# A change to a kernel

A Trainium2 kernel in raw Bass. Each change is traced through the code before it is run; then its result is given, and at the end why.

## The inputs

From the reference program:

~~~python
D_MODEL = 1024
BATCH = 1
SEQ = 1024
DEPTH = 1
DEC_BATCH = 8
DEC_SEQ = 4
PAST_LEN = 8192
PAGE_SIZE = 128
D_A = D_MODEL // 2
H_A = 4
DK = D_A // H_A
DV = D_A // H_A
D_B = D_MODEL - D_A
POOL_WINDOWS = (2, 4, 8, 16)
POOL_GROUP = D_B // len(POOL_WINDOWS)
POOL_HIST = max(POOL_WINDOWS) - 1
D_MIX = D_A + D_B
D_IN = 4 * D_A + D_B
CHUNK = 64
N_EXPERTS = 32
TOP_K = 4
D_FF = 1024
SWIGLU_LIMIT = 7.0
SWIGLU_ALPHA = 1.702
EPS = 1e-6
kernel_name = "hymba_hgrn2_pool_moe_adaln_step"
_drawn_inputs = setup_inputs
def setup_inputs(seed: int = 0) -> dict:
    key = jax.random.key(seed)
    ks = jax.random.split(key, 24)
    f32 = jnp.float32
    nrm = lambda k, shp, s: jax.random.normal(k, shp, f32) * s
    return {
        "x_prompt": nrm(ks[0], (BATCH, SEQ, D_MODEL), 1.0),
        "x_sample": nrm(ks[1], (DEC_BATCH, DEC_SEQ, D_MODEL), 1.0),
        "state_hgrn": nrm(ks[2], (DEPTH, DEC_BATCH, H_A, DK, DV), 0.5),
        "state_pool": nrm(ks[3], (DEPTH, DEC_BATCH, POOL_HIST, D_B), 1.0),
        "c_prompt": nrm(ks[4], (BATCH, D_MODEL), 1.0),
        "c_sample": nrm(ks[5], (DEC_BATCH, D_MODEL), 1.0),
        "w_ada": nrm(ks[6], (DEPTH, D_MODEL, 6 * D_MODEL), 0.5 * D_MODEL ** -0.5),
        "b_ada": nrm(ks[7], (DEPTH, 6 * D_MODEL), 0.02),
        "norm1": 1.0 + nrm(ks[8], (DEPTH, D_MODEL), 0.02),
        "norm2": 1.0 + nrm(ks[9], (DEPTH, D_MODEL), 0.02),
        "w_in": nrm(ks[10], (DEPTH, D_MODEL, D_IN), D_MODEL ** -0.5),
        "lower_bounds": nrm(ks[11], (DEPTH + 1, D_A), 0.5),
        "hgrn_norm": 1.0 + nrm(ks[12], (DEPTH, H_A, DV), 0.02),
        "w_pool": nrm(ks[13], (DEPTH, len(POOL_WINDOWS), POOL_GROUP, POOL_GROUP), POOL_GROUP ** -0.5),
        "pool_scale": 1.0 + nrm(ks[14], (DEPTH, D_B), 0.1),
        "w_out": nrm(ks[15], (DEPTH, D_MIX, D_MODEL), D_MIX ** -0.5),
        "w_router": nrm(ks[16], (DEPTH, D_MODEL, N_EXPERTS), D_MODEL ** -0.5),
        "b_router": nrm(ks[17], (DEPTH, N_EXPERTS), 0.01),
        "w_gu": nrm(ks[18], (DEPTH, N_EXPERTS, D_MODEL, 2 * D_FF), D_MODEL ** -0.5),
        "b_gu": nrm(ks[19], (DEPTH, N_EXPERTS, 2 * D_FF), 0.02),
        "w_down": nrm(ks[20], (DEPTH, N_EXPERTS, D_FF, D_MODEL), D_FF ** -0.5),
        "b_down": nrm(ks[21], (DEPTH, N_EXPERTS, D_MODEL), 0.02),
        "final_norm": 1.0 + nrm(ks[22], (D_MODEL,), 0.02),
    }
def setup_inputs(seed=0):
    import zlib
    import numpy as np
    out = dict(_drawn_inputs(seed))
    spreads = {}
    factors = {'norm1': 3.156,
     'norm2': 3.0,
     'hgrn_norm': 5.531,
     'b_router': 20.056,
     'b_gu': 8.0,
     'b_down': 42.403,
     'final_norm': 7.897}
    for name, (base, spread) in spreads.items():
        noise = np.random.default_rng([zlib.crc32(name.encode()), seed]).standard_normal(out[name].shape)
        drawn = base * np.exp(spread * noise) if base else spread * noise
        out[name] = __import__('jax').numpy.asarray(drawn.astype(out[name].dtype))
    for name, factor in factors.items():
        out[name] = (out[name] * factor).astype(out[name].dtype)
    return out
~~~

## The kernel

This version passes the check below. Parts that the changes do not touch are left out, as marked.

~~~python
# ... lines 1 to 3 stand in the diff
F32 = mybir.dt.float32
F32R = mybir.dt.float32r
BF16 = mybir.dt.bfloat16
I32 = mybir.dt.int32
U32 = mybir.dt.uint32
ALU = mybir.AluOpType
ACT = mybir.ActivationFunctionType
AX = mybir.AxisListType.X
P = 128
D = 1024
KT = D // P
H = 4
HW = H * P
D_IN = 4 * HW + HW
WINDOWS = (2, 4, 8, 16)
HIST = max(WINDOWS) - 1
NTOK = 1024
NB, TS = 8, 4
NS = NB * TS
TILES = NTOK // P
NT = NTOK + NS
NC = 1 + NB
MODS = 6
SH1, SC1, G1, SH2, SC2, G2 = range(MODS)
E = 32
TOPK = 4
FF = 1024
# ... lines 31 to 36 stand in the diff
TAIL = max(TAILS)
PARTS = 3
REGION = 12 * ITEM
SLOTS = E * REGION
GROUP, BLOCK = 6, 36
ITEMS = -(-(E + NT * TOPK // ITEM) // BLOCK) * BLOCK
ROWS = NT + P
IDLE = 1 + len(TAILS)
BLOCKS = (1, 2, 4, 8, 16, 32, 64)
BLOCKS_S = (1, 2)
CHUNKS = TILES // 2
USLOTS = 3
STEPS = 12
AHEAD_ADA = ((0, 7), (1, 3), (1, 7), (2, 3))
AHEAD_MOD = ((1, 1), (1, 5), (2, 1), (2, 5))
TILE_ADA = (0, 1, 4, 6)
TILE_MOD = (2, 3, 5, 6)
# ... lines 54 to 65 left out
def mixing(nc, a, scratch, out, keep):
    s = Signals(nc, "mix")
    with ExitStack() as ctx:
        def sb(name, shape, dt=F32):
            return ctx.enter_context(nc.sbuf_tensor(name, shape, dt))
# ... lines 71 to 105 left out
        sm = sb("sm", [P, 16])
# ... lines 107 to 143 left out
        S = sb("S", [P, HW])
# ... lines 145 to 171 left out
        c9, sig = x1buf[0:NC, :], hTf[0:NC, :]
# ... lines 173 to 222 left out
        def _(sp):
# ... lines 224 to 265 left out
            sp.wait_ge(s["list_out"], 16 * (SLOTS // P // P + PARTS))
# ... lines 267 to 289 left out
            sp.sem_inc(s["ready"], 1)
# ... lines 291 to 301 left out
            def store_h2(t):
# ... lines 303 to 305 left out
                sp.sem_inc(s["met"], 1)
# ... lines 307 to 325 left out
            for r in range(0, ROWS, P):
                n = min(P, ROWS - r)
                sp.dma_start(scratch["acc"][r:r + n, :].rearrange("p (w c) -> p w c", c=P),
                             small[0:n, :].unsqueeze(1).broadcast_to([n, KT, P])).then_inc(s["zero_out"], 16)
# ... lines 330 to 398 left out
        def _(pe):
# ... lines 400 to 412 left out
            def transpose_h(n, T):
                for half, bank in enumerate(turn_ps(n)):
# ... lines 415 to 419 left out
                    for c in range(4):
                        kt = half * 4 + c
                        src, eye = (xs[n % 2], ident) if T == P else (xs_in, ident[NS:2 * NS, NS:2 * NS])
                        last = pe.transpose(bank[:, c * T:(c + 1) * T], src[:, kt * P:(kt + 1) * P], eye[:, :])
# ... lines 424 to 448 left out
            def rows(bank, w, src, name):
# ... lines 450 to 542 left out
            def project_out_sample(t):
                pe.wait_ge(s["oT"], t + 1)
                pe.wait_ge(s["pool_y"], t + 1)
                W = D // H
                for kt in range(KT):
                    for g in range(H):
                        last = pe.matmul(L0[g * NS:(g + 1) * NS, 0:W], sample["mixT"][:, kt * NS:(kt + 1) * NS], w_out[:, kt, g * W:(g + 1) * W],
# ... lines 550 to 569 left out
            def tile(t, back):
# ... lines 571 to 588 left out
                rows(X2, w_i, hT, "i_mm")
# ... lines 590 to 596 left out
                rows(X3, w_g, hT, "g_mm")
# ... lines 598 to 602 left out
            for kt in range(KT):
                last = pe.transpose(T1[:, kt * NC:(kt + 1) * NC], sig[:, kt * P:(kt + 1) * P], ident[0:NC, 0:NC])
# ... lines 605 to 642 left out
            rows(X2, w_i, x, "i_mm")
            pe.wait_ge(s["vx"], 1)
            pe.wait_ge(s["w_g_in"], 16)
            rows(X3, w_g, x, "g_mm")
# ... lines 647 to 736 left out
        def _(act):
# ... lines 738 to 743 left out
            def norm(src, T, col, done, tag, waste, ss, rs):
                act.activation(waste, src, ACT.Square, accum_out=ss[0:T, col:col + 1]).then_inc(s["ss" + tag], 1)
                act.wait_ge(s["ss" + tag], done)
                act.activation(rs[0:T, col:col + 1], ss[0:T, col:col + 1], ACT.Sqrt, scale=1.0 / D, bias=eps[0:T, :]).then_inc(s["root" + tag], 1)
# ... lines 748 to 750 left out
            def norm_in_sample():
                act.wait_ge(s["rows_n"], 16 * (2 + NB))
                quarter = slice(NS, 2 * NS)
                act.activation(junk[quarter, :], xs_in, ACT.Square, accum_out=ss[quarter, 1:2]).then_inc(s["ss1"], 1)
                act.wait_ge(s["ss1"], TILES + 1)
                act.activation(rs[quarter, 1:2], ss[quarter, 1:2], ACT.Sqrt, scale=1.0 / D, bias=eps[quarter, :]).then_inc(s["root1"], 1)
            def split_weights(panel, units=range(KT // 2)):
# ... lines 758 to 760 left out
                for u in units:
                    act.activation(fq[:, panel, 0, 2 * u:2 * u + 2, :], raw[:, 2 * u:2 * u + 2, :], ACT.Copy).then_inc(s["fq_hi"], 1)
# ... lines 763 to 765 left out
            def high_part(n, T):
# ... lines 767 to 772 left out
                for half, bank in enumerate(turn_ps(n)):
                    act.wait_ge(s["hT_ps"], 2 * n + half + 1)
                    act.activation(dst[:, half * 4:half * 4 + 4, 0, at:at + T], bank[:, 0:4 * T].rearrange("p (k t) -> p k t", k=4), ACT.Copy).then_inc(s["h_hi"], 1)
            def high_raw(n, T):
                if n:
                    act.wait_ge(s["hT_out"], 16 * n)
                for half, bank in enumerate(turn_ps(n)):
                    act.wait_ge(s["h_lo"], 2 * n + half + 1)
                    act.activation(hTf[:, half * 4 * T:(half + 1) * 4 * T], bank[:, 0:4 * T], ACT.Copy).then_inc(s["h_raw"], 1)
            def gate_fq(n):
# ... lines 783 to 786 left out
                act.activation(ust[:, n % USLOTS, 0:N], u_ps[n % 4][:, 0:N], ACT.Sigmoid).then_inc(s["u_sg"], 1)
# ... lines 788 to 806 left out
            def keep_v(t):
                act.wait_ge(s["v_mm"], t + 1)
                act.wait_ge(s["carried"], t + 1)
                act.activation(vx[:, :, HIST:HIST + P], X3[:, :].rearrange("p (h t) -> p h t", h=H), ACT.Copy).then_inc(s["vx"], 1)
            def keep_row():
                act.wait_ge(s["sam_mm"], 1)
                act.activation(sample["row0"], X2[:, 0:P], ACT.Copy).then_inc(s["row_s"], 1)
            def keep_v_sample(t):
                act.wait_ge(s["v_mm"], t + 1)
                act.activation(vxs[:, :, :, HIST:HIST + TS], X2[:, 0:H * NS].rearrange("p (h b t) -> p h b t", h=H, b=NB), ACT.Copy)
                act.activation(vtc, X2[:, 0:H * NS], ACT.Copy).then_inc(s["vtc"], 1)
            def keep_hist():
                act.wait_ge(s["hist_ps"], 1)
                act.activation(vxs[:, :, :, 0:HIST], X3[:, 0:H * NB * HIST].rearrange("p (h b t) -> p h b t", h=H, b=NB), ACT.Copy).then_inc(s["vx"], 1)
            def keep_i_sample():
                act.wait_ge(s["sam_mm"], 2)
                for m in range(H):
                    last = act.activation(sample["v"][0:NS, m * P:(m + 1) * P], X3[m * NS:(m + 1) * NS, 0:P], ACT.Copy)
                last.then_inc(s["v"], 1)
            def gate_g_sample():
                act.wait_ge(s["sam_mm"], 3)
                for m in range(H):
                    last = act.activation(sample["gs"][0:NS, m * P:(m + 1) * P], T1[m * NS:(m + 1) * NS, 0:P], ACT.Sigmoid)
                last.then_inc(s["sgg"], 1)
            def keep_i(t):
                act.wait_ge(s["i_mm"], t + 1)
                act.activation(v[:, :], X2[:, :], ACT.Copy).then_inc(s["v"], 1)
            def gate_g(t):
                act.wait_ge(s["g_mm"], t + 1)
                act.activation(gs[:, :], X3[:, :], ACT.Sigmoid).then_inc(s["sgg"], 1)
            def k_rows(t, T, bank):
                act.wait_ge(s["kT_ps"], t + 1)
                act.activation(of(T)["kT"][0:T, :], bank[0:T, :], ACT.Copy).then_inc(s["kT"], 1)
            def norm_o(t, T):
# ... lines 841 to 846 left out
                act.activation(rs[0:T, 2:2 + H], ss[0:T, 2:2 + H], ACT.Sqrt, scale=1.0 / P, bias=eps[0:T, :]).then_inc(s["rooto"], 1)
            def o_cols(t, T):
                act.wait_ge(s["oT_ps"], t + 1)
                act.activation(of(T)["mixT"][:, 0:H * T], T0[:, 0:H * T], ACT.Copy).then_inc(s["oT"], 1)
            def soften(t, T):
                act.wait_ge(s["nmax"], t + 1)
                act.activation(sm[0:T, 1:5], top[0:T, 0:TOPK], ACT.Exp, bias=sm[0:T, 0:1], accum_out=sm[0:T, 5:6]).then_inc(s["etop"], 1)
# ... lines 854 to 859 left out
            def h2_low(t, T):
                act.wait_ge(s["h2T_ps"], 2 * t + 1)
                act.activation(h2T[:, 0:4 * T], T0[:, 0:4 * T], ACT.Copy).then_inc(s["h2T_lo"], 1)
# ... lines 863 to 895 left out
            act.activation(sig, c9, ACT.Sigmoid).then_inc(s["c_sig"], 1)
            act.wait_ge(s["cols"], 2)
            act.activation(lb[:, :], lbd[:, :], ACT.Sigmoid).then_inc(s["c_sig"], 1)
# ... lines 899 to 903 left out
            for p in range(2, EARLY):
                store_mod(p)
                act.wait_ge(s["spread"], p + 1)
                act.activation(add1[:, (p - 2) * 512:(p - 1) * 512], ada_ps[p][:, :], ACT.Copy).then_inc(s["add1"], 1)
# ... lines 908 to 968 left out
            act.activation(row_p[:, :], X2[:, :], ACT.Copy).then_inc(s["vrow"], 1)
            act.wait_ge(s["vrow_ps"], 2)
            act.activation(row_s, X0[0:NS, :], ACT.Copy).then_inc(s["vrow"], 1)
# ... lines 972 to 983 left out
        def _(dve):
# ... lines 985 to 999 left out
            def norm_in(n, T):
                col = 6 + n % 2
                invert(rs, T, col, 1, "1", n + 1)
                for half in range(2):
                    cut = slice(half * 512, (half + 1) * 512)
# ... lines 1005 to 1011 left out
            def norm_in_sample():
# ... lines 1013 to 1018 left out
                for half in range(2):
                    cut = slice(half * 512, (half + 1) * 512)
# ... lines 1021 to 1023 left out
            def split_weights(panel, units=range(KT // 2)):
                raw = (w_v, w_i)[panel]
                for u in units:
                    dve.wait_ge(s["fq_hi"], panel * 4 + u + 1)
                    cut = slice(2 * u, 2 * u + 2)
                    dve.tensor_tensor(fq[:, panel, 1, cut, :], raw[:, cut, :], fq[:, panel, 0, cut, :].bitcast(F32), ALU.subtract).then_inc(s["fq_lo"], 1)
            def low(n, T):
                dst, at = part_of(n, T)
                for half, bank in enumerate(turn_ps(n)):
                    dve.wait_ge(s["h_hi"], 2 * n + half + 1)
                    cut = slice(half * 4, half * 4 + 4)
# ... lines 1035 to 1054 left out
            def take(t, T, i):
# ... lines 1056 to 1059 left out
                dve.sem_inc(s["met"], 1)
                mask = ident if i == 0 else masks[i - 1]
                dve.copy_predicated(of(T)["A"][0:T, 0:n].rearrange("p (h t) -> p h t", h=H),
                                    mask[0:T, 0:T].bitcast(I32).unsqueeze(1).broadcast_to([T, H, T]),
# ... lines 1064 to 1109 left out
            def residual(t, j):
# ... lines 1111 to 1114 left out
                cut = slice(j * 512, (j + 1) * 512)
# ... lines 1116 to 1125 left out
            def residual_sample():
                W = D // H
                dve.wait_ge(s["out_mm"], 2 * TILES + 2)
                for g in range(H):
                    cut = slice(g % 2 * W, g % 2 * W + W)
                    dve.tensor_tensor(h2_s[:, g // 2, cut], L0[g * NS:(g + 1) * NS, 0:W], gate1_s[:, g // 2, cut], ALU.mult).then_inc(s["half"], 1)
# ... lines 1132 to 1144 left out
            def add_state(j):
                dve.wait_ge(s["S_dec"], j + 1)
                dve.wait_ge(s["S_s_mm"], j + 1)
                rows = S0[:, j, :, :].rearrange("p h v -> p (h v)")
                dve.tensor_tensor(rows, rows, state_ps[j][:, :], ALU.add).then_inc(s["S_s"], 1)
            def norm_out(t, T):
                invert(rs, T, 1, 1, "2", t + 1)
                for half in range(2):
                    cut = slice(half * 512, (half + 1) * 512)
# ... lines 1154 to 1162 left out
            def choose(t, T):
                done = t * STEPS
                dve.wait_ge(s["lg"], t + 1)
                dve.sem_inc(s["met"], 1)
                dve.max(top[0:T, :], lg[0:T, :]).then_inc(s["rt"], 1)
                dve.wait_ge(s["rt"], done + 1)
                dve.tensor_scalar(sm[0:T, 0:1], top[0:T, 0:1], -1.0, None, ALU.mult).then_inc(s["nmax"], 1)
# ... lines 1170 to 1178 left out
            def weigh(t, T):
                done = t * STEPS
                dve.wait_ge(s["etop"], t + 1)
                dve.reciprocal(sm[0:T, 6:7], sm[0:T, 5:6]).then_inc(s["rt"], 1)
                dve.wait_ge(s["rt"], done + 5)
                dve.tensor_scalar(sm[0:T, 8:12], sm[0:T, 1:5], sm[0:T, 6:7], None, ALU.mult).then_inc(s["rt"], 1)
                dve.wait_ge(s["rt"], done + 6)
                for c in range(TOPK):
                    last = dve.tensor_scalar(hotp[0:T, c * E:(c + 1) * E], iota_e[0:T, :], topf[0:T, c:c + 1], sm[0:T, 8 + c:9 + c], ALU.is_equal, ALU.mult)
# ... lines 1188 to 1191 left out
                dve.wait_ge(s["rt"], done + 8)
                dve.tensor_copy(pd, pos[0:T, :].unsqueeze(1)).then_inc(s["rt"], 1)
            def place(t, T, bank):
                done = t * STEPS
                dve.wait_ge(s["rank_mm"], t + 1)
                dve.wait_ge(s["rt"], done + 9)
                dve.tensor_tensor(pos[0:T, :], bank[0:T, 0:E], slot0[0:T, :], ALU.add).then_inc(s["rt"], 1)
                dve.wait_ge(s["rt"], done + 10)
                dve.tensor_tensor(hot[0:T, :].rearrange("p (c e) -> p c e", c=TOPK), hot[0:T, :].rearrange("p (c e) -> p c e", c=TOPK),
                                  pos[0:T, :].unsqueeze(1).broadcast_to([T, TOPK, E]), ALU.mult).then_inc(s["rt"], 1)
                dve.tensor_tensor(slot0[:, :], slot0[:, :], bank[:, E:2 * E], ALU.add).then_inc(s["rank_used"], 1)
                dve.wait_ge(s["rt"], done + 11)
                dve.tensor_reduce(slotf[0:T, :], hot[0:T, :].rearrange("p (c e) -> p c e", c=TOPK), AX, ALU.add).then_inc(s["rt"], 1)
                dve.wait_ge(s["rt"], done + 12)
                if T == P:
                    dve.wait_ge(s["slotc_free"], t + 1)
# ... lines 1208 to 1214 stand in the diff
                    logits(t - 2, P)
                between = {}
                if back == 2:
                    between[3] = (lambda: choose(t - 2, P),)
                if back:
                    between[5] = (lambda: residual(t - 1, 0),)
                levels(t, between)
                if back:
                    residual(t - 1, 1)
                carry_state(t)
                norm_o(t, P)
                pool_scaled(t, P)
                decays(t + 1, P, P)
                for i in range(PRE):
                    border(t + 1, P, i, BLOCKS[i])
                if first_tile(t):
# ... lines 1231 to 1241 left out
            dve.sem_inc(s["h2_out"], 16)
            dve.sem_inc(s["slotc_free"], 1)
# ... lines 1244 to 1250 left out
            dve.tensor_tensor(sig, sig, c9, ALU.mult).then_inc(s["c_silu"], 1)
# ... lines 1252 to 1263 left out
            for half in range(2):
                cut = slice(half * 512, (half + 1) * 512)
# ... lines 1266 to 1395 left out
            dve.tensor_scalar(ic[0:M, 10:11], ic[0:M, 5:6], float(ITEM + TAILS[0]), None, ALU.is_gt)
            dve.tensor_scalar(ic[0:M, 9:10], ic[0:M, 5:6], float(ITEM + TAIL), float(len(TAILS)), ALU.is_gt, ALU.mult).then_inc(s["im0"], 1)
# ... lines 1398 to 1407 left out
        def _(pool):
# ... lines 1409 to 1421 left out
            def keys(t, T):
# ... lines 1423 to 1426 left out
                pool.sem_inc(s["met"], 1)
# ... lines 1428 to 1438 left out
            def windows(t, T, nb, src):
# ... lines 1440 to 1446 left out
                for g, w in enumerate(WINDOWS):
# ... lines 1448 to 1455 left out
                    pool.sem_inc(s["met"], 1)
                    d_out = wd[:, g * T:(g + 1) * T].rearrange("p (b t) -> p b t", b=nb)
                    full = dst[:, 0, :, nw - tt:nw]
                    if first_tile(t):
                        pool.tensor_tensor(d_out[:, :, 0:RAMP], full[:, :, 0:RAMP], icnt[:, g, :].unsqueeze(1), ALU.mult)
# ... lines 1461 to 1466 left out
            def carry(t):
                pool.wait_ge(s["pool_d"], t + 1)
                pool.sem_inc(s["met"], 1)
# ... lines 1470 to 1473 left out
            def list_slots(t, T):
                pool.wait_ge(s["slotc"], t + 1)
                pool.sem_inc(s["met"], 1)
                slots, line = (slotc, entry) if T == P else (slotc_s, entry_s)
                for c in range(TOPK):
                    pool.indirect_dma_start(scratch["slots"][:, :], bass.IndirectOffsetOnAxis(ap=slots[0:T, c:c + 1], axis=0),
                                            line[0:T, c, :], None).then_inc(s["listed"], 16)
            def listed(t):
                pool.wait_ge(s["listed"], 64 * t + 64)
                pool.sem_inc(s["slotc_free"], 1)
# ... lines 1484 to 1494 left out
            def tile(t, back):
# ... lines 1496 to 1500 left out
                windows(t + 1, P, 1, vx[:, :, :].unsqueeze(2))
# ... lines 1502 to 1565 left out
            for j, part in enumerate(bias_parts):
# ... lines 1567 to 1569 left out
                if j < PARTS - 1:
# ... lines 1571 to 1590 left out
            pool.wait_ge(s["list_out"], 16 * (SLOTS // P // P + PARTS))
# ... lines 1592 to 1594 left out
            pool.sem_inc(s["carried"], 1)
# ... lines 1596 to 1598 left out
            windows(0, P, 1, vx[:, :, :].unsqueeze(2))
# ... lines 1600 to 1643 left out
def experts(nc, a, scratch, out, keep):
    s = Signals(nc, "moe")
    GU, GRAINS, RING = 2 * KT, 3 * KT, 8
# ... lines 1647 to 1650 left out
    with ExitStack() as ctx:
        def sb(name, shape, dt=F32):
            return ctx.enter_context(nc.sbuf_tensor(name, shape, dt))
# ... lines 1654 to 1656 left out
        hi = [sb(f"hi{j}", [P, 2, 512], F32R) for j in range(RING)]
        lo = [sb(f"lo{j}", [P, 2, 512], F32R) for j in range(RING)]
        table = sb("table", [1, (ITEMS + 2) * 3], I32)
        identm = keep["ident"]
        bgu = sb("bgu", [P, 2 * FF], BF16)
        eye = sb("eye", [P, E])
        sel = sb("sel", [P, P], BF16)
        idx, idx_u = keep["idx"], keep["idx_u"]
        spark = sb("spark", [1, 2])
        nxt = sb("nxt", [P, 3], I32)
        now = sb("now", [P, 3], I32)
        idx_t = sb("idx_t", [P, 3], I32)
        nxt_t = sb("nxt_t", [P, 3], I32)
        nxt_u = sb("nxt_u", [P, 3], I32)
        now_u = sb("now_u", [P, 3], I32)
        now_t = sb("now_t", [P, 3], I32)
        xg_t = sb("xg_t", [TAIL, D])
# ... lines 1674 to 1681 stand in the diff
        act_t = act1[:, 512:1024]
        pg = [[ps(f"pg{u}{b}") for b in range(2)] for u in range(2)]
        py = [ps("py0"), ps("py1")]
        pt = [ps("pt0"), ps("pt1")]
        block = ctx.enter_context(nc.Block())
        gu_view = a["w_gu"][0].rearrange("e (k p) n -> e k p n", p=P)
        dn_view = a["w_down"][0].rearrange("e (k p) n -> e p k n", p=P)
        ALL = TILES + 1
        tiles = [(t, NS if t == TILES else P) for t in range(ALL)]
        pdense = keep["pdense"]
        late = [raw[c][:, half, :] for c in range(RING // 2, KT + DN) for half in range(2)]
        early = [raw[c][:, half, :] for c in range(RING // 2) for half in range(2)]
        x1 = late[0:ALL]
        gate2, fnorm, gate2_s, bdown = late[ALL], late[ALL + 1], late[ALL + 2], late[ALL + 3]
        bdown_g = early[7]
        acc = late[ALL + 4:] + early
        FIRST = len(late) - ALL - 4
        STACK = 3 * E
# ... lines 1700 to 1702 left out
        sq = pair
        ppT = [pg[0][1], pg[1][1], pg[0][0]]
        z = [py, pg[0], pg[1], pt]
# ... lines 1706 to 1720 left out
        def per_class(eng, body, head=None, foot=None):
# ... lines 1722 to 1727 left out
            def split(i, cls):
                with eng.If(cls < 1):
                    body(i, 0)
                with eng.Else():
                    with eng.If(cls < 2):
                        body(i, TAILS[0])
                    with eng.Else():
                        body(i, TAILS[1])
            rounds(eng, choose)
        def chunk(q):
            return ORDER[q][0] if q < GU else KT + (q - GU) // 2
        def part(T, u):
            return slice(None) if T == TAILS[0] else u
        def per_group(T):
            return T * FF // P
        def aT_t(T):
            return xs_t[:, 0:KT * T].rearrange("p (c t) -> p c t", t=P)
        def grain(q):
            if q < GU:
                return raw[chunk(q)][:, :, ORDER[q][1] * 512:(ORDER[q][1] + 1) * 512]
            return raw[chunk(q)][:, q % 2, :].rearrange("p (u n) -> p u n", u=2)
        def wait_used(eng, i, q):
            if q < GRAINS - 1:
                eng.wait_ge(s["used"], i * (GRAINS - 1) + q + 1)
            else:
                eng.wait_ge(s["y_mm1"], i + 1)
        @block.sync
        def _(sp):
            sp.dma_start(table[:, :], scratch["table"].rearrange("i c -> (i c)").unsqueeze(0)).then_inc(s["table"], 16)
            sp.dma_start(bgu[0:PARTS * E, :], scratch["bias"]).then_inc(s["b_in"], 16)
            for c in range(KT):
                sp.sem_inc(s[f"raw{c}"], 16)
# ... lines 1760 to 1770 left out
            def wait_freed(i, c):
                if c < KT:
                    wait_used(sp, i, FREED[c] - 1)
                else:
                    wait_used(sp, i, GU + 2 * (c - KT) + 1)
# ... lines 1776 to 1790 left out
            def rows_of(k):
# ... lines 1792 to 1794 left out
                elif k == ALL:
                    sp.dma_start(gate2, scratch["mod"][0:1, G2 * D:].broadcast_to([P, D])).then_inc(s["rows"], 16)
                elif k == ALL + 1:
                    sp.dma_start(fnorm, a["final_norm"].unsqueeze(0).broadcast_to([P, D])).then_inc(s["rows"], 16)
# ... lines 1799 to 1818 left out
        def _(pool):
            def load_slots(item):
                first = field(pool, item, 2, SLOTS - ITEM - TAIL)
                pool.dma_start(idx[:, :], scratch["slots"][bass.ds(first, P), :]).then_inc(s["idx"], 16)
                for T, rows in zip(TAILS, (idx_t, idx_u)):
                    for g in range(P // T):
                        pool.dma_start(rows[g * T:(g + 1) * T, :], scratch["slots"][bass.ds(first + P, T), :]).then_inc(s["idx"], 16)
            def gather(item):
                pool.wait_ge(s["idx"], item * 112)
                pool.sem_inc(s["met"], 1)
# ... lines 1829 to 1833 left out
            def rotate(item):
                pool.wait_ge(s["xg"], item * 16 + 16)
                pool.wait_ge(s["xg_t"], item * 16 + 16)
                pool.sem_inc(s["met"], 1)
# ... lines 1838 to 1845 left out
            for g in range(P // TAILS[0]):
                pool.dma_start(idx_t[g * TAILS[0]:(g + 1) * TAILS[0], :], scratch["slots"][P:P + TAILS[0], :]).then_inc(s["first_idx_t"], 16)
            pool.dma_start(now[:, :], scratch["slots"][0:P, :]).then_inc(s["y_out"], 32)
            pool.wait_ge(s["table"], 16)
            pool.wait_ge(s["first_idx_t"], 16 * (P // TAILS[0]))
            rotate(0)
            def head(i):
# ... lines 1853 to 1855 left out
                pool.sem_inc(s["met"], 1)
                pool.tensor_copy(now[:, :], nxt[:, :])
                pool.tensor_copy(now_t[:, :], nxt_t[:, :])
                pool.tensor_copy(now_u[:, :], nxt_u[:, :]).then_inc(s["now"], 1)
                pool.wait_ge(s["now"], i + 1)
                pool.wait_ge(s["xt_ps"], i + 1)
                pool.sem_inc(s["met"], 1)
                gather_tail()
                rotate(i + 1)
            def scatter(i, tail, done, ends):
                if tail:
                    pool.wait_ge(s["y_t"], i + 2)
                    pool.sem_inc(s["met"], 1)
                    pool.indirect_dma_start(scratch["acc"][:, :], bass.IndirectOffsetOnAxis(ap=now_u[0:tail, 1:2], axis=0),
                                            pair[0:tail, :], None, compute_op=ALU.add).then_inc(s[done], 16)
                pool.wait_ge(s["y0"], i + 2)
                pool.wait_ge(s["y1"], i + 2)
                pool.sem_inc(s["met"], 1)
                pool.indirect_dma_start(scratch["acc"][:, :], bass.IndirectOffsetOnAxis(ap=now[:, 1:2], axis=0),
                                        y[:, :], None, compute_op=ALU.add).then_inc(s[done], 16 if tail else 32)
                if ends:
                    pool.wait_ge(s["idx"], i * 112 + 224)
                    pool.sem_inc(s["met"], 1)
            def item(i, tail):
                with pool.If(field(pool, i + 1, 0, IDLE) < IDLE):
                    scatter(i, tail, "y_out", False)
                with pool.Else():
                    scatter(i, tail, "last", True)
            per_class(pool, item, head)
            pool.wait_ge(s["rows"], 32)
            for t, T in tiles[:TILES]:
                pool.wait_ge(s[f"acc{t}"], 16)
                pool.tensor_tensor(acc[t][0:T, :], acc[t][0:T, :], gate2[0:T, :], ALU.mult).then_inc(s["gated"], 1)
        @block.tensor
        def _(pe):
            def transpose_rows(item, half, bank=pt[1]):
                if half == 0:
                    pe.wait_ge(s["xg"], item * 16 + 16)
                elif bank is pt[1]:
                    pe.wait_ge(s["xlo"], item * 2 + 1)
                for c in range(4):
# ... lines 1897 to 1903 stand in the diff
            def down_hi(kt, n):
                q = GU + kt
                pe.matmul(py[n][:, :], aT[:, kt, 0, :], hi[q % RING][:, n, :], start=(kt == 0), stop=False)
                pe.matmul(py[n][:, :], aT[:, kt, 0, :], lo[q % RING][:, n, :], start=False, stop=False)
            def down_lo(kt, n):
                return pe.matmul(py[n][:, :], aT[:, kt, 1, :], hi[(GU + kt) % RING][:, n, :], start=False, stop=(kt == KT - 1))
            def tail_rows(i, T):
                pe.wait_ge(s["xg_t"], i * 16 + 16)
                pe.sem_inc(s["met"], 1)
                for kt in range(KT):
                    last = pe.transpose(pt[0][:, kt * T:(kt + 1) * T], xg_t[0:T, kt * P:(kt + 1) * P], identm[0:T, 0:T])
                last.then_inc(s["xt_ps"], 1)
            def tail_bias(T):
                W = per_group(T)
                for u in range(W // 256):
                    for g in range(P // T):
                        pe.matmul(py[u][g * T:(g + 1) * T, :], sel[:, 0:T],
                                  bgu[:, :].rearrange("e (u n) -> e u n", u=2)[:, part(T, u), g * W:(g + 1) * W], start=True, stop=False)
            def tail_up(kt, T):
                W = per_group(T)
                for u in range(W // 256):
                    for g in range(P // T):
                        last = pe.matmul(py[u][g * T:(g + 1) * T, :], xs_t[:, kt * T:(kt + 1) * T], raw[kt][:, part(T, u), g * W:(g + 1) * W],
                                         start=False, stop=(kt == KT - 1))
                return last
            def tail_act(i, T):
                pe.wait_ge(s["act_t"], i + 1)
                for c in range(per_group(T) // P):
                    last = pe.transpose(pg[0][0][:, c * P:(c + 1) * P], act_t[:, c * P:(c + 1) * P], identm[:, :])
                last.then_inc(s["aTt_ps"], 1)
            def tail_down(kt, T):
                W = per_group(T)
                g, c = kt // (W // P), kt % (W // P)
                for n in range(P // T):
                    last = pe.matmul(pg[1][0][n * T:(n + 1) * T, 0:W], aT_t(T)[:, c, g * T:(g + 1) * T],
                                     raw[KT + kt // 2][:, kt % 2, n * W:(n + 1) * W], start=(kt == 0), stop=(kt == KT - 1))
                return last
            def down_tail(i, first, T):
                for c in range(2):
                    pe.wait_ge(s[f"raw{KT + first // 2 + c}"], i * 16 + 16)
                for k in range(4):
                    last = tail_down(first + k, T)
                return last
            HEAD, FOOT = 4, 4
            def bias(i, b):
                if b == 0:
# ... lines 1950 to 1956 stand in the diff
                kt, b = ORDER[q]
                pe.wait_ge(s["lo"], i * GRAINS + q + 1)
                wh, wl = hi[q % RING], lo[q % RING]
                for u in range(2):
                    pe.matmul(pg[u][b][:, :], xs[:, kt, 0, :], wh[:, u, :], start=False, stop=False)
                    pe.matmul(pg[u][b][:, :], xs[:, kt, 0, :], wl[:, u, :], start=False, stop=False)
                for u in range(2):
                    last = pe.matmul(pg[u][b][:, :], xs[:, kt, 1, :], wh[:, u, :], start=False, stop=(kt == KT - 1))
                last.then_inc(s["used"], 1)
            def down_grain(i, kt):
                pe.wait_ge(s["lo"], i * GRAINS + GU + kt + 1)
                for n in range(2):
                    down_hi(kt, n)
                if kt % 4 == 0:
                    pe.wait_ge(s["alo"], i * 2 + kt // 4 + 1)
                for n in range(2):
# ... lines 1973 to 1979 left out
            def item(i, tail):
                if tail:
                    tail_rows(i, tail)
                else:
                    for name in ("xt_ps", "gt_mm", "aTt_ps", "yt_mm"):
                        pe.sem_inc(s[name], 1)
                for q in range(HEAD, GU):
                    if tail and q in TAILED:
                        pe.wait_ge(s["lo"], i * GRAINS + q + 1)
                    if tail and q == min(TAILED):
                        pe.wait_ge(s["xt"], i + 1)
                        pe.wait_ge(s["y0"], i + 1)
                        pe.wait_ge(s["y1"], i + 1)
                        pe.sem_inc(s["met"], 1)
                        tail_bias(tail)
                    if tail:
                        for k in TAILED.get(q, ()):
                            last = tail_up(k, tail)
                        if q == GU - 5:
                            last.then_inc(s["gt_mm"], 1)
                    up_grain(i, q)
                transpose_act(i, 0)
                if tail:
                    tail_act(i, tail)
                transpose_rows(i + 1, 0)
                pe.wait_ge(s["aT"], i * 2 + 1)
                pe.wait_ge(s["y0"], i + 1)
                pe.wait_ge(s["y1"], i + 1)
                for kt in range(FOOT):
# ... lines 2009 to 2012 left out
                    if tail and kt == 0:
                        pe.wait_ge(s["aT_t"], i + 1)
                        down_tail(i, 0, tail)
                    down_grain(i, kt)
                pe.wait_ge(s["aT"], i * 2 + 2)
                if tail:
                    down_tail(i, FOOT, tail).then_inc(s["yt_mm"], 1)
# ... lines 2020 to 2030 left out
            def run_in(count):
                for k in range(count):
                    pe.matmul(pg[k % 2][1][:, 0:P], identm[:, :], identm[:, :], start=True, stop=True)
# ... lines 2034 to 2069 left out
                    last = pe.matmul(z[t % 4][c][0:T, :], left, right, start=(t == TILES), stop=True)
                last.then_inc(s["bias"], 1)
            residual_rows(*tiles[0])
            for t in range(1, TILES):
                residual_rows(*tiles[t])
                bias_rows(*tiles[t - 1])
            bias_rows(*tiles[TILES - 1])
            pe.wait_ge(s["sum"], TILES - 3)
            bias_rows(*tiles[TILES])
        @block.scalar
        def _(act):
            def split_hi(i, q):
                act.wait_ge(s[f"raw{chunk(q % GRAINS)}"], (i + q // GRAINS) * 16 + 16)
                if q >= RING:
                    wait_used(act, i, q - RING)
                act.activation(hi[q % RING][:, :, :], grain(q % GRAINS), ACT.Copy).then_inc(s["hi"], 1)
            def rows_hi(item, half, bank=pt[1]):
# ... lines 2087 to 2110 stand in the diff
                act_cols(i, 0)
                if tail:
                    act.wait_ge(s["aTt_ps"], i + 1)
                    act.activation(aT_t(tail), pg[0][0][:, 0:per_group(tail)].rearrange("p (c t) -> p c t", t=P), ACT.Copy).then_inc(s["aT_t"], 1)
                squash(i, 1)
                rows_hi(i + 1, 0)
                split_hi(i, GU + 5)
                split_hi(i, GU + 6)
                act_cols(i, 1)
                rows_hi(i + 1, 1)
                split_hi(i, GU + 7)
# ... lines 2122 to 2137 stand in the diff
            act.sem_inc(s["y0"], 1)
            act.sem_inc(s["y_t"], 1)
            for q in range(5):
                split_hi(0, q)
            for half in range(2):
                rows_hi(0, half, pt[1 - half])
            for q in range(5, RING):
                split_hi(0, q)
            act.wait_ge(s["table"], 16)
            per_class(act, item)
            act.activation(spark[:, 1:2], spark[:, 0:1], ACT.Sqrt).then_inc(s["act_end"], 1)
            act.wait_ge(s["dve_end"], 1)
            for j in range(3):
                act.wait_ge(s["pT_ps"], j + 1)
                n, rows = (4 * P, STACK) if j < 2 else (NS, E)
                act.activation(pT[j][:, 0:n], ppT[j][0:rows, 0:n], ACT.Copy).then_inc(s["pT"], 1)
            act.wait_ge(s["bdown_g"], 1)
            act.activation(bd[0:STACK, :, :], bdown_g[0:STACK, :].rearrange("p (c n) -> p c n", c=2), ACT.Copy).then_inc(s["bd_hi"], 1)
            act.wait_ge(s["epsc"], 1)
            for t, T in tiles:
                act.wait_ge(s["sum"], t + 1)
                act.activation(sq[0:T, :], acc[t][0:T, :], ACT.Square, accum_out=ss[0:T, t:t + 1]).then_inc(s["ss"], 1)
                act.wait_ge(s["ss"], t + 1)
                act.activation(r[0:T, t:t + 1], ss[0:T, t:t + 1], ACT.Sqrt, scale=1.0 / D, bias=eps[0:T, :]).then_inc(s["root"], 1)
        @block.vector
        def _(dve):
            def split_lo(i, q):
                dve.wait_ge(s["hi"], i * GRAINS + q + 1)
                dve.tensor_tensor(lo[q % RING][:, :, :], grain(q % GRAINS), hi[q % RING][:, :, :].bitcast(F32), ALU.subtract).then_inc(s["lo"], 1)
            def rows_lo(item, half, bank=pt[1]):
                dve.wait_ge(s["xhi"], item * 2 + half + 1)
                dve.tensor_tensor(xs[:, half * 4:half * 4 + 4, 1, :], bank[:, :].rearrange("p (k t) -> p k t", k=4),
# ... lines 2170 to 2209 stand in the diff
                                  aT[:, b * 4:b * 4 + 4, 0, :].bitcast(F32), ALU.subtract).then_inc(s["alo"], 1)
            def select(item, e=None):
                if e is None:
                    e = field(dve, item, 1, E - 1)
                dve.tensor_copy(sel[:, :].unsqueeze(1), eye[:, bass.ds(e, 1)].unsqueeze(2).broadcast_to([P, 1, P])).then_inc(s["sel"], 1)
            def head(i):
                for q in range(RING, GU + 3):
                    split_lo(i, q)
            def item(i, tail):
# ... lines 2219 to 2225 stand in the diff
                for q in range(GU + 3, GU + 5):
                    split_lo(i, q)
                act_lo(i, 0)
                swiglu(i, 1)
                rows_lo(i + 1, 0)
                split_lo(i, GU + 5)
                split_lo(i, GU + 6)
                act_lo(i, 1)
                rows_lo(i + 1, 1)
                select(i + 1)
                split_lo(i, GU + 7)
                for q in range(RING):
# ... lines 2238 to 2248 stand in the diff
            dve.wait_ge(s["eye"], 1)
            select(0, 0)
            for half in range(2):
                rows_lo(0, half, pt[1 - half])
            for q in range(5, RING):
                split_lo(0, q)
            dve.wait_ge(s["table"], 16)
            per_class(dve, item, head, foot)
            dve.engine_nop().then_inc(s["dve_end"], 1)
            dve.memset(eps[:, :], EPS).then_inc(s["epsc"], 1)
            dve.wait_ge(s["rows"], 32)
            dve.wait_ge(s["bdown"], 48)
            dve.wait_ge(s["act_end"], 1)
            dve.wait_ge(s["dve_end"], 1)
            dve.tensor_tensor(bdown_g[0:STACK, :], bdown[0:STACK, :], gate2[0:STACK, :], ALU.mult).then_inc(s["bdown_g"], 1)
            for j in range(2):
# ... lines 2265 to 2270 left out
            def gated(t, T):
                dve.wait_ge(s["bias"], t + 1)
                dve.wait_ge(s["gated"], t + 1)
                for c in range(2):
                    cut = slice(c * 512, (c + 1) * 512)
                    last = dve.tensor_tensor(acc[t][0:T, cut], acc[t][0:T, cut], z[t % 4][c][0:T, :], ALU.add)
                last.then_inc(s["sum"], 1)
            def gated_sample(t, T):
                dve.wait_ge(s[f"acc{t}"], 16)
                dve.wait_ge(s["bias"], t + 1)
                for c in range(2):
                    cut = slice(c * 512, (c + 1) * 512)
# ... lines 2283 to 2308 left out
def build(nc, a, out):
    def dram(name, shape, dt=F32):
        return nc.dram_tensor(name, shape, dt, kind="Internal").ap()
    scratch = {
# ... lines 2313 to 2322 left out
        "bias": dram("bias_parts", (PARTS * E, 2 * FF), BF16),
    }
    with ExitStack() as ctx:
        keep = {
            "pdense": ctx.enter_context(nc.sbuf_tensor("pdense", [P, TILES + 1, E], F32)),
            "ident": ctx.enter_context(nc.sbuf_tensor("ident", [P, P], F32)),
# ... lines 2329 to 2343 left out
def kernel(**inputs):
    import numpy as np
    import concourse.bacc as bacc
    from concourse.bass_utils import run_bass_kernel_spmd
# ... lines 2348 to 2356 left out
~~~

## The check

Each version is built for the chip and then run in the instruction-level simulator with its race detector on. The run must end, and the outputs must be finite and agree with the reference within bounds. A version can fail by a data race, a semaphore race, a deadlock, NaN or inf, wrong values, a read of memory that it has not written, or a refusal by the build. The simulator fills memory that was never written with NaN and refuses most reads of bytes that still belong to an earlier tile.

## Change 1, to the kernel above

~~~diff
--- before.py
+++ after.py
@@ -1,3 +1,4 @@
+import math
 from contextlib import ExitStack
 import concourse.bass as bass
 from concourse import mybir
@@ -31,6 +32,7 @@
 FT = FF // P
 LIMIT = 7.0
 ALPHA = 1.702
+CAP = ALPHA * LIMIT / (1.0 + math.exp(-ALPHA * LIMIT))
 EPS = 1e-6
 ITEM = P
 TAILS = (32, 64)
@@ -1208,7 +1210,7 @@
                 slots, line = (slotc, entry) if T == P else (slotc_s, entry_s)
                 en = entries[0:T, bass.ds(t, 1)] if not isinstance(t, int) else entries[0:T, t:t + 1]
                 dve.tensor_copy(line[:, :, 0:2], en.unsqueeze(2).broadcast_to([T, TOPK, 2]))
-                dve.tensor_copy(line[:, :, 2:3].bitcast(F32), sm[0:T, 8:12].unsqueeze(2))
+                dve.tensor_scalar(line[:, :, 2:3].bitcast(F32), sm[0:T, 8:12].unsqueeze(2), 1.0 / ALPHA, None, ALU.mult)
                 dve.tensor_copy(slots[:, :], slotf[0:T, :]).then_inc(s["slotc"], 1)
             def tile(t, back):
                 if back == 2:
@@ -1674,8 +1676,8 @@
         xs_t = sb("xs_t", [P, KT * TAIL])
         xg = sb("xg", [P, D])
         xs = sb("xs", [P, KT, 2, P], F32R)
-        sig, pair = sb("sigm", [P, 512]), sb("pair", [P, FF])
-        gate, up = pair[:, 0:512], pair[:, 512:1024]
+        pair = sb("pair", [P, FF])
+        ups = [pair[:, 0:512], pair[:, 512:1024]]
         act1 = sb("actm", [P, FF])
         aT = sb("aT", [P, FT, 2, P], F32R)
         y = act1
@@ -1897,7 +1899,7 @@
                     last = pe.transpose(bank[:, c * P:(c + 1) * P], xg[:, (half * 4 + c) * P:(half * 4 + c + 1) * P], identm[:, :])
                 last.then_inc(s["x_ps"], 1)
             def transpose_act(i, b):
-                pe.wait_ge(s["act"], i * 2 + b + 1)
+                pe.wait_ge(s["act"], i * 2 + b + 3)
                 for c in range(4):
                     last = pe.transpose(pt[0][:, c * P:(c + 1) * P], act1[:, (b * 4 + c) * P:(b * 4 + c + 1) * P], identm[:, :])
                 last.then_inc(s["aT_ps"], 1)
@@ -1950,7 +1952,7 @@
                     pe.wait_ge(s["sel"], i + 1)
                     pe.wait_ge(s["xlo"], i * 2 + 2)
                     pe.wait_ge(s["y_t"], i + 1)
-                pe.wait_ge(s["up"], i * 2 + 1 + b)
+                pe.wait_ge(s["act"], i * 2 + 1 + b)
                 for u in range(2):
                     pe.matmul(pg[u][b][:, :], sel[:, :], bgu[:, u * FF + b * 512:u * FF + (b + 1) * 512], start=True, stop=False)
             def up_grain(i, q):
@@ -2087,24 +2089,24 @@
                 act.wait_ge(s["x_ps"], item * 2 + half + 1)
                 act.activation(xs[:, half * 4:half * 4 + 4, 0, :], bank[:, :].rearrange("p (k t) -> p k t", k=4), ACT.Copy).then_inc(s["xhi"], 1)
             def squash(i, b):
-                act.wait_ge(s["gate"], i * 2 + b + 1)
-                act.activation(sig[:, :], gate[:, :], ACT.Sigmoid, scale=ALPHA).then_inc(s["sig"], 1)
+                wait_used(act, i, (GU - 4 if b == 0 else GU) - 1)
+                act.activation(pg[0][b][:, :], pg[0][b][:, :], ACT.Silu, scale=ALPHA).then_inc(s["glu"], 1)
             def act_cols(i, b):
                 act.wait_ge(s["aT_ps"], i * 2 + b + 1)
                 act.activation(aT[:, b * 4:b * 4 + 4, 0, :], pt[0][:, :].rearrange("p (k t) -> p k t", k=4), ACT.Copy).then_inc(s["aT"], 1)
             def item(i, tail):
-                act.activation(spark[:, 1:2], spark[:, 0:1], ACT.Sigmoid)
+                act.activation(spark[:, 1:2], spark[:, 0:1], ACT.Silu)
                 if tail:
                     act.wait_ge(s["xt_ps"], i + 1)
                     act.activation(xs_t[:, 0:KT * tail], pt[0][:, 0:KT * tail], ACT.Copy).then_inc(s["xt"], 1)
                 for q in range(RING, GU + 3):
                     split_hi(i, q)
                 if not tail:
-                    for name in ("xt", "sig_t", "aT_t", "y_t"):
+                    for name in ("xt", "glu_t", "aT_t", "y_t"):
                         act.sem_inc(s[name], 1)
                 if tail:
-                    act.wait_ge(s["gate_t"], i + 1)
-                    act.activation(sig[:, 0:per_group(tail)], gate[:, 0:per_group(tail)], ACT.Sigmoid, scale=ALPHA).then_inc(s["sig_t"], 1)
+                    act.wait_ge(s["gt_mm"], i + 1)
+                    act.activation(py[0][:, 0:per_group(tail)], py[0][:, 0:per_group(tail)], ACT.Silu, scale=ALPHA).then_inc(s["glu_t"], 1)
                 squash(i, 0)
                 for q in range(GU + 3, GU + 5):
                     split_hi(i, q)
@@ -2122,16 +2124,20 @@
                 if tail:
                     act.wait_ge(s["yt_mm"], i + 1)
                     T, W = tail, per_group(tail)
+                    act.wait_ge(s["now"], i + 1)
+                    weight = now_t if T == TAILS[0] else now_u
                     for n in range(P // T):
-                        last = act.activation(pair[0:T, n * W:(n + 1) * W], pg[1][0][n * T:(n + 1) * T, 0:W], ACT.Copy)
+                        rows = slice(n * T, (n + 1) * T)
+                        last = act.activation(pair[0:T, n * W:(n + 1) * W], pg[1][0][rows, 0:W], ACT.Copy, scale=weight[rows, 2:3].bitcast(F32))
                     last.then_inc(s["y_t"], 1)
                 for q in range(RING - 2):
                     split_hi(i, GRAINS + q)
                 act.wait_ge(s["y_mm0"], i + 1)
                 act.wait_ge(s["y_out"], i * 32 + 32)
-                act.activation(y[:, 0:512], py[0][:, :], ACT.Copy).then_inc(s["y0"], 1)
+                act.wait_ge(s["now"], i + 1)
+                act.activation(y[:, 0:512], py[0][:, :], ACT.Copy, scale=now[:, 2:3].bitcast(F32)).then_inc(s["y0"], 1)
                 act.wait_ge(s["y_mm1"], i + 1)
-                act.activation(y[:, 512:1024], py[1][:, :], ACT.Copy).then_inc(s["y1"], 1)
+                act.activation(y[:, 512:1024], py[1][:, :], ACT.Copy, scale=now[:, 2:3].bitcast(F32)).then_inc(s["y1"], 1)
                 for q in range(RING - 2, RING):
                     split_hi(i, GRAINS + q)
             act.wait_ge(s["spark"], 1)
@@ -2170,40 +2176,26 @@
                                   xs[:, half * 4:half * 4 + 4, 0, :].bitcast(F32), ALU.subtract).then_inc(s["xlo"], 1)
             def swiglu(i, b):
                 wait_used(dve, i, (GU - 4 if b == 0 else GU) - 1)
-                if b:
-                    dve.wait_ge(s["act"], i * 2 + 1)
-                else:
+                if b == 0:
                     dve.wait_ge(s["act_t"], i + 1)
                     dve.wait_ge(s["y_out"], i * 32 + 32)
-                dve.tensor_scalar(gate[:, :], pg[0][b][:, :], LIMIT, None, ALU.min).then_inc(s["gate"], 1)
-                dve.tensor_scalar(up[:, :], pg[1][b][:, :], -LIMIT, LIMIT, ALU.max, ALU.min).then_inc(s["up"], 1)
-                dve.wait_ge(s["sig"], i * 2 + b + 1)
-                dve.wait_ge(s["now"], i + 1)
-                dve.scalar_tensor_tensor(out=gate[:, :], in0=gate[:, :], scalar=now[:, 2:3].bitcast(F32), in1=sig[:, :],
-                                         op0=ALU.mult, op1=ALU.mult).then_inc(s["glu"], 1)
+                dve.tensor_scalar(ups[b], pg[1][b][:, :], 1.0 - LIMIT, 1.0 + LIMIT, ALU.max, ALU.min).then_inc(s["up"], 1)
+                dve.wait_ge(s["up"], i * 2 + b + 1)
                 dve.wait_ge(s["glu"], i * 2 + b + 1)
-                dve.wait_ge(s["up"], i * 2 + b + 3)
                 if b:
                     dve.wait_ge(s["aTt_ps"], i + 1)
-                dve.scalar_tensor_tensor(out=act1[:, b * 512:(b + 1) * 512], in0=up[:, :], scalar=1.0, in1=gate[:, :],
-                                         op0=ALU.add, op1=ALU.mult).then_inc(s["act"], 1)
+                dve.scalar_tensor_tensor(out=act1[:, b * 512:(b + 1) * 512], in0=pg[0][b][:, :], scalar=CAP, in1=ups[b],
+                                         op0=ALU.min, op1=ALU.mult).then_inc(s["act"], 1)
             def swiglu_tail(i, T):
                 W = per_group(T)
-                gate_ps = py[0][:, 0:W]
                 up_ps = py[0][:, W:2 * W] if T == TAILS[0] else py[1][:, :]
-                weight = (now_t if T == TAILS[0] else now_u)[:, 2:3].bitcast(F32)
                 dve.wait_ge(s["gt_mm"], i + 1)
                 dve.wait_ge(s["y_out"], i * 32 + 32)
-                dve.tensor_scalar(gate[:, 0:W], gate_ps, LIMIT, None, ALU.min).then_inc(s["gate_t"], 1)
-                dve.tensor_scalar(up[:, 0:W], up_ps, -LIMIT, LIMIT, ALU.max, ALU.min).then_inc(s["up_t"], 1)
-                dve.wait_ge(s["sig_t"], i + 1)
-                dve.wait_ge(s["now"], i + 1)
-                dve.scalar_tensor_tensor(out=gate[:, 0:W], in0=gate[:, 0:W], scalar=weight, in1=sig[:, 0:W],
-                                         op0=ALU.mult, op1=ALU.mult).then_inc(s["glu_t"], 1)
+                dve.tensor_scalar(ups[1][:, 0:W], up_ps, 1.0 - LIMIT, 1.0 + LIMIT, ALU.max, ALU.min).then_inc(s["up_t"], 1)
+                dve.wait_ge(s["up_t"], i + 1)
                 dve.wait_ge(s["glu_t"], i + 1)
-                dve.wait_ge(s["up_t"], i + 1)
-                dve.scalar_tensor_tensor(out=act_t[:, 0:W], in0=up[:, 0:W], scalar=1.0, in1=gate[:, 0:W],
-                                         op0=ALU.add, op1=ALU.mult).then_inc(s["act_t"], 1)
+                dve.scalar_tensor_tensor(out=act_t[:, 0:W], in0=py[0][:, 0:W], scalar=CAP, in1=ups[1][:, 0:W],
+                                         op0=ALU.min, op1=ALU.mult).then_inc(s["act_t"], 1)
             def act_lo(i, b):
                 dve.wait_ge(s["aT"], i * 2 + b + 1)
                 dve.tensor_tensor(aT[:, b * 4:b * 4 + 4, 1, :], pt[0][:, :].rearrange("p (k t) -> p k t", k=4),
@@ -2219,7 +2211,7 @@
                 if tail:
                     swiglu_tail(i, tail)
                 else:
-                    for name in ("gate_t", "up_t", "glu_t", "act_t"):
+                    for name in ("up_t", "act_t"):
                         dve.sem_inc(s[name], 1)
             def foot(i):
                 swiglu(i, 0)
@@ -2238,11 +2230,12 @@
                     split_lo(i, GRAINS + q)
             dve.memset(spark[:, 0:1], 0.0).then_inc(s["spark"], 1)
             dve.sem_inc(s["y1"], 1)
-            dve.sem_inc(s["up"], 2)
+            dve.sem_inc(s["act"], 2)
             for j in range(PARTS):
                 dve.tensor_copy(eye[j * E:(j + 1) * E, :], identm[j * E:(j + 1) * E, j * E:(j + 1) * E])
-            dve.memset(eye[PARTS * E:P, :], 0.0)
-            dve.memset(bgu[PARTS * E:P, :], 0.0)
+            dve.memset(eye[PARTS * E:P, :], 1.0)
+            dve.memset(bgu[PARTS * E:P, 0:FF], 0.0)
+            dve.memset(bgu[PARTS * E:P, FF:2 * FF], 1.0 / (P - PARTS * E))
             dve.engine_nop().then_inc(s["eye"], 1)
             for q in range(5):
                 split_lo(0, q)
~~~

### Trace

1. Hunks in order.
- `import math`, `CAP` = ALPHA·L·sigmoid(ALPHA·L).
- `list_slots` producer: the weight column of `line` becomes weight/ALPHA.
- SBUF: `sig` is removed; `gate, up` become `ups[0]`, `ups[1]`, the two halves of `pair`.
- PE: `transpose_act` waits `act` at +3; `bias` waits `act` instead of `up`.
- ACT: `squash` runs Silu in place on `pg[0][b]`; the tail runs Silu in place on `py[0][:, 0:W]`; `glu`, `glu_t` move to ACT; the copies to `pair` and `y` gain `scale=`.
- DVE: `swiglu` and `swiglu_tail` clip `up` to [1-L, 1+L], then take min with CAP and multiply; DVE's `sem_inc`s of `gate_t`, `glu_t` for items without a tail are dropped; `act` is preset to 2 instead of `up`.
- `eye` rows 96..127 become 1.0; `bgu` rows 96..127 become 0 for gate columns and 1/32 for up columns.

2. Does the arithmetic hold? Silu(ALPHA·g) = ALPHA·g·sigmoid(ALPHA·g). It rises for positive g and is negative for negative g, so min with CAP equals clipping g at L. The extra ALPHA is taken out by `1.0 / ALPHA` in the slot entry. `hotp` still takes its weights from `sm[0:T, 8 + c:9 + c]`, which the diff leaves unscaled, so the bias path is not divided. Values agree.

3. Does the +1 arrive? `sel` copies column e of `eye`, so its rows 96..127 are 1. The bias matmul sums 32 · 1/32 = 1 into up columns and 0 into gate columns. 1/32 is exact in BF16. For T = 32, `part` is `slice(None)`, W = 256, and the bias gives 256 gate columns then 256 up columns in `py[0]`. For T = 64, W = 512, gate goes to `py[0]` and up to `py[1]`. The clip bounds are shifted by 1 to match.

4. `act` counting. Preset 2, then two per item. Item 0: `bias(0,0)` waits 1 and `bias(0,1)` waits 2, both met by the preset. `transpose_act(0,0)` waits 3 and `(0,1)` waits 4, the first and second real increments. `bias(1,0)` waits 3, so `pg[0][0]` and `pg[1][0]` are consumed before being overwritten; the `up` wait on DVE precedes that `act` increment. A middle item i=5 waits 11 and 12 for bias, and 13 and 14 for transposes; the last follows the same formula. These counts close.

5. `up` and `glu`. `up` starts at 0 and `swiglu` waits i·2+b+1 after its own increment, which covers the same-engine read-after-write of `ups[b]`. `glu` gets two ACT increments per item, waited at i·2+b+1. `up_t` and `glu_t` advance once per item, by a real instruction in tails and by `sem_inc` otherwise. Could ACT's `sem_inc` for i+1 pass ahead of item i's wait? ACT must first pass `act_cols(i, ·)`, which needs `aT_ps`, hence `act` of item i, which DVE issues after the tail wait. That closes it.

6. The removed `dve.wait_ge(s["act"], i * 2 + 1)` for b=1 protected shared gate and up buffers. `ups[0]` and `ups[1]` are separate now, and b=0 waits `act_t` i+1 before b=1 reuses the `ups[1]` that the tail read. `y_out` is still waited on before either half of `pair` is written. ACT writes `pair` only after `yt_mm`, which follows `pe.wait_ge(s["aT"], i * 2 + 2)`, hence both `act` increments.

7. New reads of `now`, `now_t`, `now_u` on ACT. Each follows `act.wait_ge(s["now"], i + 1)`. Could the pool rewrite them too soon? `scatter` waits `y0`, `y1` at i+2, and `y_t` in tails, and those increments ride on the very copies that read the weights. The next `head` comes after `scatter` on the pool. Replication into `now_t[n*T:(n+1)*T]` comes from the grouped loads into `idx_t`, `idx_u`, so row n·T+r carries row r's weight. Covered.

8. Operand legality. ScalarE may read and write PSUM in 4-byte dtypes, so in-place FP32 Silu is allowed. Each `scalar_tensor_tensor` has one PSUM tensor (`in0`) and one SBUF tensor (`in1`), within the one-PSUM-input limit. Partition start 96 for the memsets is a quadrant start.

9. Bank use in `squash` and `swiglu`. ACT rewrites `pg[0][b]` while DVE reads `pg[1][b]`: different banks. DVE reads `pg[0][b]` only after `glu`. No collision there.

10. Bank use in the tail, T = 32. ACT: `act.wait_ge(s["gt_mm"], i + 1)`, then Silu reads and writes `py[0][:, 0:256]` on 128 partitions. DVE: `dve.wait_ge(s["gt_mm"], i + 1)`, `y_out`, then `tensor_scalar(ups[1][:, 0:W], up_ps, ...)` with `up_ps = py[0][:, W:2 * W]`, columns 256..511 of the same bank. Is there an order between them? ACT does not wait `up_t`. DVE waits `glu_t` only after this read. The preceding `split_lo(GU+2)` orders DVE after `split_hi(GU+2)`, not after the Silu that ACT issues next. Both wait on the same `gt_mm`, so nothing orders them.

11. Do disjoint columns save it? The Trainium skill's PSUM page states that any two different engines on one bank × quadrant at once raise `PSUM_COLLISION`, with disjoint columns included, and ACT against DVE included. Before the change, DVE alone read `py[0]` at this point and ACT read SBUF `gate`. For T = 64, up is in `py[1]`, so only the 32-row class is exposed. 1056 tokens times 4 over 32 experts average 132 rows, so short 32-row tails are to be expected.

12. Timing: ACT may finish its 256 columns while DVE is still in `split_lo(GU+2)`, so a physical overlap is not assured; an ordering-based detector does not need one.

13. Other places: `tail_act` writes `pg[0][0]` after `transpose_act(i, 0)`, hence after its `act`. `down_hi` starts `py` after that same point, and `swiglu(i, 0)` waits `act_t`, so the tail's last read of `py[0]` is over. Lines 1973-1979 and 2020-2030 are left out.

14. Weighing: values, counts and buffer reuse hold. The one fault found is the unordered ACT write and DVE read in bank `py[0]` for T = 32. The forecast is a data race by PSUM bank conflict; the doubt is whether the detector counts disjoint columns of one bank.

Verdict before the run: it fails with a data race (chance of passing: 32 in 100).

### Result

The version failed with a data race.

~~~text
PsumBankConflict: PSUM bank conflict (core 0): DVE READ(py0) and the earlier Activation WRITE(py0) both use PSUM bank 4, partitions 0-31, and nothing orders them: the earlier instruction is Activation instruction #405 and engine DVE is only synchronized with Activation instructions through #404.
Prior Instruction I-7223 : ACT Activation wait:S[moe_gt_mm]>=R[Activation_tmp_7157] out=[dt.float32@py0_set:[[512, 128], [1, 256]]] in=[dt.float32@py0_set:[[512, 128], [1, 256]], 0, 1.702, 0] func=ActivationFunctionType.Silu  update:S[moe_glu_t]++1
Current Instruction I-7742 : DVE TensorScalarPtr wait:S[moe_y_out]>=R[DVE_tmp_7739] out=[dt.float32@pair_set+512:[[1024, 128], [1, 256]]] in=[dt.float32@py0_set+256:[[512, 128], [1, 256]], -6, 8] op0=AluOpType.max reverse0=False op1=AluOpType.min reverse1=False apply_transpose=False is_tensor_scalar_addr=False is_scalar_tensor_tensor=False is_tensor_tensor_scan=False negate_second_output=False  update:S[moe_up_t]++1
~~~

## Trying a fix

Step 10 found this: ACT #405 (I-7223) is the Silu on `py[0]` columns 0..255, and DVE I-7742 the clip of columns 256..511, in bank 4. DVE must take `glu_t` before clipping; that existing wait need only move up.

~~~diff
--- before.py
+++ after.py
@@ -2192,7 +2192,7 @@
                 dve.wait_ge(s["gt_mm"], i + 1)
                 dve.wait_ge(s["y_out"], i * 32 + 32)
+                dve.wait_ge(s["glu_t"], i + 1)
                 dve.tensor_scalar(ups[1][:, 0:W], up_ps, 1.0 - LIMIT, 1.0 + LIMIT, ALU.max, ALU.min).then_inc(s["up_t"], 1)
                 dve.wait_ge(s["up_t"], i + 1)
-                dve.wait_ge(s["glu_t"], i + 1)
                 dve.scalar_tensor_tensor(out=act_t[:, 0:W], in0=py[0][:, 0:W], scalar=CAP, in1=ups[1][:, 0:W],
                                          op0=ALU.min, op1=ALU.mult).then_inc(s["act_t"], 1)
~~~

The clip now follows completion of the Silu, so the two accesses to `py[0]` are ordered. No count changes. No cycle arises: the Silu needs `gt_mm` and the ACT work before it, none of which needs this clip. The main pair uses separate banks, `pg[0][b]` and `pg[1][b]`. A pass is likely; the remaining doubt is a second fault after the old stopping point, perhaps through left-out lines. Chance of passing: 83 in 100.

The patched version passed the check.

The run confirms that the moved `glu_t` wait removes the conflict and that nothing else fails in this check; the patched version was not run on a chip. The patch cures the fault with a real order. The "must" above is too strong: a wait for `up_t` on ACT before the Silu would order the same pair; that form was not run. For T = 64, where gate and up lie in different banks, the moved wait orders more than needed. The rest of the change stays.

## Why change 1 failed

The deciding rule is bank × quadrant, not address; it stands in the message and in the Trainium skill's PSUM page. Before the change DVE alone read this bank here, and ACT's Sigmoid read SBUF `gate`. The page reports that colliding readers mostly get wrong data, while a write colliding only with a read landed intact. The Silu reads the bank as well as writing it, so its own input is exposed too, not only the clip's. On a chip the harm needs the two to overlap in time; no such run is shown here.

The trace in hindsight. The forecast was right. Steps 10 and 11 decided it, and they hold. The result settles step 14's doubt, whether disjoint columns count: the message reports the conflict with the read at offset 256. Step 12's view that no physical overlap is needed is borne out too, since the message speaks only of missing order. Step 13 leaves lines 1973-1979 and 2020-2030 unseen; the verdict does not rest on them. Step 11's 132 rows per expert is an average (1056 · 4 / 32) and only suggests 32-row tails; the 256-column accesses in the message are those of the 32-row class. The patched version passed, so this check shows no second fault behind the first.

To carry over. When a step that reads or writes PSUM moves to another engine, list, for each tile class, every access by a different engine to the same bank and 32-partition quadrant, and require an order for each even where the columns are disjoint.
